# A change to a kernel

A Trainium2 kernel in raw Bass. Each change is traced through the code before it is run; then its result is given, and at the end why.

## The inputs

From the reference program:

~~~python
D_MODEL = 1024
BATCH = 1
SEQ = 256
DEPTH = 1
CHUNK = 64
N_META = 16
BLOCK = math.gcd(N_META, CHUNK)
N_MIXERS = 2
N_LAYERS_A = (DEPTH + N_MIXERS - 1) // N_MIXERS
N_LAYERS_B = DEPTH // N_MIXERS
EPS = 1e-6
D_FF = 2816
A_HEADS = 8
A_DK = D_MODEL // 2 // A_HEADS
A_DV = D_MODEL // A_HEADS
A_CONV = 4
A_QK = A_HEADS * A_DK
A_V = A_HEADS * A_DV
A_COLS = 2 * A_QK + 2 * A_V + 2 * A_HEADS
B_HEADS = 8
B_DK = 128
B_DV = D_MODEL // B_HEADS
B_F = B_HEADS * B_DK
B_I = B_HEADS * B_DV
B_COLS = 2 * B_F + 2 * B_I
DEPTH_2 = 2
N_A_LAYERS = DEPTH_2 // 2
N_B_LAYERS = DEPTH_2 - N_A_LAYERS
NEG_INF = -1e30
GDN_QK_HEADS = 8
GDN_V_HEADS = 16
GDN_HEAD_DIM = 128
GDN_QK_DIM = GDN_QK_HEADS * GDN_HEAD_DIM
GDN_V_DIM = GDN_V_HEADS * GDN_HEAD_DIM
GDN_CONV_DIM = 2 * GDN_QK_DIM + GDN_V_DIM
GDN_IN_DIM = GDN_CONV_DIM + GDN_V_DIM + 2 * GDN_V_HEADS
GDN_CONV_WIDTH = 4
GDN_CHUNK = 64
SWA_Q_HEADS = 16
SWA_KV_HEADS = 4
SWA_GROUP = SWA_Q_HEADS // SWA_KV_HEADS
SWA_WINDOW = 128
def setup_inputs(seed=0):
    out = dict(first_inputs(seed))
    for name, value in second_inputs(seed + 1).items():
        if name != "x":
            out[name + "_2"] = value
    return out
def setup_inputs(seed=0):
    import zlib
    import numpy as np
    out = dict(_drawn_inputs(seed))
    spreads = {}
    factors = {'a_conv_b': 3.451,
     'a_norm_w_2': 4.205,
     'a_out_norm_w_2': 6.774,
     'kv_norm_w_2': 8.0,
     'b_norm_w_2': 8.0,
     'b_sinks_2': 197.091,
     'ffn_norm_w_2': 4.184,
     'ffn_conv_b_2': 4.063,
     'final_norm_w_2': 22.533,
     'rel_bias_table_2': 3.201}
    for name, (base, spread) in spreads.items():
        noise = np.random.default_rng([zlib.crc32(name.encode()), seed]).standard_normal(out[name].shape)
        drawn = base * np.exp(spread * noise) if base else spread * noise
        out[name] = jnp.asarray(drawn.astype(out[name].dtype))
    for name, factor in factors.items():
        out[name] = (out[name] * factor).astype(out[name].dtype)
    return out
~~~

## The kernel

This version passes the check below. Parts that the changes do not touch are left out, as marked.

~~~python
from contextlib import ExitStack
import concourse.bass as bass
import numpy as np
from concourse import mybir
F32 = mybir.dt.float32
F32R = mybir.dt.float32r
ALU = mybir.AluOpType
ACT = mybir.ActivationFunctionType
AX = mybir.AxisListType
P = 128
D = 1024
DC = D // P
SEQ = 256
META = 16
TM = SEQ + META
FF = 2816
FC = FF // P
EPS = 1e-6
# ... lines 19 to 21 left out
GDN_V = 16
# ... lines 23 to 27 left out
SLOTS = 4
TILES = 8
MEMSETS = 6
VEC = {}
# ... lines 32 to 36 left out
    VEC[_name] = _at
    _at += _n
VECS = _at
C_ID, C_NEVER, C_HALF = 0, P, 2 * P
# ... lines 41 to 56 left out
class Steps:
    def __init__(self, sem, names):
        self.sem, self.names, self.at = sem, list(names), 0
    def prime(self, eng):
        eng.sem_inc(self.sem, len(self.names))
    def done(self, instruction, name):
        assert self.names[self.at % len(self.names)] == name, (self.names[self.at % len(self.names)], name)
        self.at += 1
        instruction.then_inc(self.sem, 1)
    def past(self, name):
        return self.sem, len(self.names) + self.names.index(name) + 1
    def wait(self, eng, it, name, back=0):
        n = len(self.names)
        eng.wait_ge(self.sem, (it + (1 - back)) * n + self.names.index(name) + 1)
class Stage:
    def __init__(self, name, weights, iters, units, banks, T, rhs, off=0, look=None, wide=None):
        self.name, self.weights, self.iters, self.units = name, weights, iters, units
        self.banks, self.T, self.rhs, self.off = banks, T, rhs, off
        self.look = look if look is not None else len(banks)
        self.groups = 1 + max(g for u in units for g, _ in u)
        self.first_k = {g: min(k for u in units for q, k in u if q == g) for g in range(self.groups)}
        self.last_k = {g: max(k for u in units for q, k in u if q == g) for g in range(self.groups)}
        self.unit_of = {g: max(n for n, u in enumerate(units) if any(q == g for q, _ in u)) for g in range(self.groups)}
# ... lines 80 to 86 left out
def whole(groups, ks=DC):
# ... lines 88 to 96 left out
def program(nc, a):
    with ExitStack() as ctx:
        def sem(name):
            return ctx.enter_context(nc.semaphore(name))
# ... lines 101 to 119 left out
        H = sb("H", [P, DC, TM])
        xreg_size = 2 * DC * TM * 4
        xreg = region(xreg_size)
        raw = [sb(f"raw{i}", [P, TILES, P]) for i in range(SLOTS)]
        WH = [sb(f"wh{i}", [P, TILES, P], F32R) for i in range(SLOTS)]
        WL = [sb(f"wl{i}", [P, TILES, P], F32R) for i in range(SLOTS)]
        vec = sb("vec", [P, VECS])
# ... lines 127 to 129 left out
        R = row("R")
        RC = row("RC", (P, 4))
        ACC = row("ACC")
        TP = [row(f"tp{i}", (P, 3 + TM)) for i in range(2)]
        scratch = sb("scratch", [P, 2])
# ... lines 135 to 143 left out
        SQB, CV, SG, PR, SC = (buf[i:i + 2] for i in range(0, 10, 2))
# ... lines 145 to 148 left out
        gains = {n: vec[:, VEC[n]:VEC[n] + DC] for n in ("g0", "g1", "g2", "g3", "g4", "g5", "ga", "gkv", "gb", "gf0",
                                                        "gf1", "gfin")}
        def v(name, i):
            return vec[:, VEC[name] + i:VEC[name] + i + 1] if isinstance(i, int) else vec[:, bass.ds(VEC[name] + i, 1)]
        ident = cst[:, C_ID:C_ID + P]
        eps = scratch[:, 0:1]
        bank = [ctx.enter_context(nc.psum_tensor(f"bank{i}", [P, 512], F32)) for i in range(8)]
        AH, AL = carve(big, big_size, AH=([P, FC, TM], F32R), AL=([P, FC, TM], F32R))
        YG, SQ = carve(ext, ext_size, YG=([P, DC, TM], F32), SQ=([P, DC, TM], F32))
# ... lines 158 to 162 left out
        X, A = (XH, XL), (AH, AL)
# ... lines 164 to 171 left out
        up1 = stage("up1", a["w_up1"], 11, up_units, [0, 1, 2, 3], TM, X, wide=[4, 5, 6, 7])
# ... lines 173 to 209 left out
        down4 = stage("down4", a["w_down4"], 4, down_units, [2, 3], SEQ, A)
        for st in stages:
            st.pool_lo = {3} if st in (up3, up4) else set()
        for s, t in zip(stages, stages[1:]):
            s.next = t
        stages[-1].next = None
        s_raw = [sem(f"s_raw{i}") for i in range(SLOTS)]
        s_hi = [sem(f"s_hi{i}") for i in range(SLOTS)]
# ... lines 218 to 225 stand in the diff
        s_h = sem("s_h")
        s_xh, s_xl = sem("s_xh"), sem("s_xl")
        s_sq, s_ss = sem("s_sq"), sem("s_ss")
# ... lines 229 to 235 stand in the diff
        def unit_done(eng, st, it, u):
            eng.wait_ge(s_pe[u % SLOTS], turn(st, it, u) + 2)
        def group_done(eng, st, it, g):
            unit_done(eng, st, it, len(st.units) - 1 if st.opening(it) else st.unit_of[g])
        def group(st, it, g):
            return st.g0 + it * st.groups + g
        def evacuated(eng, st, it, g):
            eng.wait_ge(s_ev, group(st, it, g) + 5)
        def warm(eng, func):
            eng.activation(scratch[:, 1:2], scratch[:, 0:1], func)
        def load_opening(eng, st, u):
            s = u % SLOTS
            eng.wait_ge(s_lo[s], turn(st, 0, u) + 1)
            eng.dma_start(raw[s][:, :, :].rearrange("p (g k) m -> p g k m", g=4),
                          st.weights[0].rearrange("p (g k) m -> p g k m", g=4)[:, :, 2 * u:2 * u + 2, :]
                          ).then_inc(s_raw[s], 16)
        def load_pairs(eng, st, u):
            s = u % SLOTS
            eng.wait_ge(s_lo[s], turn(st, 0, u) + 1)
            eng.dma_start(raw[s][:, :, :].rearrange("p (g k) m -> p g (k m)", g=2),
                          st.weights[u % 2].rearrange("p (g k) m -> p g (k m)", g=2)[:, :, 4 * (u // 2) * P:
                                                                                     4 * (u // 2 + 1) * P]
                          ).then_inc(s_raw[s], 16)
        def run_dma(eng):
            for st in stages:
# ... lines 261 to 268 left out
                if st is mqk:
                    for n in range(2 * SLOTS):
                        eng.wait_ge(s_lo[n % SLOTS], turn(st, n // SLOTS, n % SLOTS) + 1)
                        eng.dma_start(raw[n % SLOTS][:, :, :], st.weights[n % 2, :, n // 2 * DC:n // 2 * DC + DC, :]
                                      ).then_inc(s_raw[n % SLOTS], 16)
# ... lines 274 to 279 left out
                with eng.Fori(int(st.wide is not None), st.iters) as it:
                    for u, tiles in enumerate(st.units):
                        s, n = u % SLOTS, len(tiles)
                        eng.wait_ge(s_lo[s], turn(st, it, u) + 1)
                        eng.dma_start(raw[s][:, 0:n, :], st.weights[bass.ds(it, 1), :, st.at[u]:st.at[u] + n, :]
                                      .rearrange("i p n m -> p (i n) m")).then_inc(s_raw[s], 16)
        def split_hi(eng, st, it, u):
            s, n = u % SLOTS, len(st.units[u])
            k = turn(st, it, u)
            eng.wait_ge(s_raw[s], (k + 1) * 16)
            eng.wait_ge(s_pe[s], k + 1)
            eng.activation(WH[s][:, 0:n, :], raw[s][:, 0:n, :], ACT.Copy).then_inc(s_hi[s], 1)
        def split_lo(eng, st, it, u):
            s, n = u % SLOTS, len(st.units[u])
            eng.wait_ge(s_hi[s], turn(st, it, u) + 1)
            eng.tensor_tensor(WL[s][:, 0:n, :], raw[s][:, 0:n, :], WH[s][:, 0:n, :].bitcast(F32),
                              ALU.subtract).then_inc(s_lo[s], 1)
# ... lines 297 to 307 left out
        def walk(eng, kind, st, c, hooks):
            U = len(st.units)
            todo = order(c, kind)
            lags = [item[0] for item in todo if item != "split"]
            def opening():
# ... lines 313 to 316 left out
                for u in range(U):
                    for item in todo:
                        if item != "split" and u >= item[0]:
                            item[1](eng, 0, u - item[0])
            def body(it, last, first):
                for u in range(U):
                    n = u + SLOTS
                    if first and kind in ("dve", "pool") and u in hooks:
# ... lines 325 to 330 stand in the diff
                                split(eng, kind, st, it + 1, n - U)
                            elif st.next is not None:
# ... lines 333 to 338 stand in the diff
                            item[1](eng, it - 1, u - item[0] + U)
            start = 0
            if st.wide is not None:
                opening()
                start = 1
            elif st.iters > 1 and (hooks or max(lags) > 0):
                body(0, False, True)
                start = 1
            if st.iters - 1 > start:
                with eng.Fori(start, st.iters - 1) as it:
                    body(it, False, False)
            body(st.iters - 1, True, st.iters == 1)
            for u in range(U, U + max(lags)):
                for item in todo:
                    if item != "split" and u - item[0] < U:
                        item[1](eng, st.iters - 1, u - item[0])
# ... lines 355 to 365 stand in the diff
                        eng.matmul(out, WL[u][:, 2 * g + j, :], xh, start=False, stop=False)
                    eng.wait_ge(s_xl, n.x0 + k + 1)
                    for g in range(G):
                        mm = eng.matmul(bank[st.wide[g]][:, 0:T], WH[u][:, 2 * g + j, :], xl, start=False,
                                        stop=k == DC - 1)
                mm.then_inc(s_pe[u], 1)
        def psum(st, it, g):
            c0 = g % 2 * SEQ if st in (gout0, mout0, so0) else 0
            return bank[st.bank_of(it, g)][:, c0:c0 + st.T]
        def multiply_unit(eng, st, it, u, rhs_wait=None, ahead=False):
            (hi, lo), t0, T, s = st.rhs, st.off, st.T, u % SLOTS
            eng.wait_ge(s_lo[s], turn(st, it, u) + 2)
# ... lines 378 to 389 left out
        def keep_warm(eng, n):
            for _ in range(n):
                eng.matmul(bank[7][:, 0:P], mean[:, :], ones[:, :], start=True, stop=True)
        def multiply(eng, st, hooks=None, rhs_wait=None):
# ... lines 394 to 398 left out
            if st.wide is not None:
# ... lines 400 to 404 left out
                eng.wait_ge(s_cst, 16)
# ... lines 406 to 425 left out
        class Root(Norm):
# ... lines 427 to 430 left out
            def stat(self, eng):
                for i, t in enumerate(self.at):
                    mm = eng.matmul(self.col[:, i:i + 1], ACC[:, t:t + P], mean[:, 0:1], start=True, stop=True)
                mm.then_inc(s_st, 1)
            def root(self, eng):
                eng.wait_ge(s_st, self.i)
                eng.activation(RC[:, 0:len(self.at)], self.col, ACT.Sqrt, bias=eps, scale=1.0).then_inc(s_rt, 1)
            def inverse(self, eng):
                eng.wait_ge(s_rt, self.i)
                eng.reciprocal(RC[:, 0:len(self.at)], RC[:, 0:len(self.at)]).then_inc(s_rc, 1)
# ... lines 441 to 447 stand in the diff
        def norm_before(gain, T, h_from):
            o = Root(3, T)
            o.gain, o.T, o.off, o.h = gain, T, TM - T, h_from
            o.x0, n_x[0] = n_x[0], n_x[0] + DC
            o.sq, n_sq[0] = n_sq[0], n_sq[0] + DC
            o.ss, n_ss[0] = n_ss[0], n_ss[0] + DC - 1
            o.r, n_r[0] = n_r[0], n_r[0] + 1
            def high(eng, c):
                o.h(eng, c)
                eng.activation(XH[:, c, 0:T], H[:, c, o.off:TM], ACT.Identity, bias=0.0,
                               scale=gains[gain][:, c:c + 1]).then_inc(s_xh, 1)
            def square(eng, c):
                o.h(eng, c)
                eng.activation(SQ[:, c, 0:T], H[:, c, o.off:TM], ACT.Square).then_inc(s_sq, 1)
            def act(eng):
                for c in range(DC):
                    high(eng, c)
                    square(eng, c)
            def low(eng, c):
                o.h(eng, c)
                eng.wait_ge(s_xh, o.x0 + c + 1)
                eng.scalar_tensor_tensor(XL[:, c, 0:T], H[:, c, o.off:TM], gains[gain][:, c:c + 1],
                                         XH[:, c, 0:T].bitcast(F32), ALU.mult, ALU.subtract).then_inc(s_xl, 1)
            def add(eng, c):
                if c == 0:
                    return
                eng.wait_ge(s_sq, o.sq + c + 1)
                if c > 1:
                    eng.wait_ge(s_ss, o.ss + c - 1)
                eng.tensor_tensor(ACC[:, 0:T], (SQ[:, 0, 0:T] if c == 1 else ACC[:, 0:T]), SQ[:, c, 0:T],
                                  ALU.add).then_inc(s_ss, 1)
            def pe(eng):
                eng.wait_ge(s_ss, o.ss + DC - 1)
                o.stat(eng)
            def copy(eng):
                o.spread_done(eng)
                eng.activation(R[:, 0:T], bank[3][:, 0:T], ACT.Copy).then_inc(s_r, 1)
            def rstd(eng):
                o.root(eng)
                copy(eng)
            o.copy = copy
            o.high, o.square, o.act, o.low, o.add, o.pe, o.rstd = high, square, act, low, add, pe, rstd
            o.ready = lambda eng: eng.wait_ge(s_r, o.r + 1)
            return o
        def norm_streamed(st, which=0):
# ... lines 493 to 495 left out
            def pe(eng):
                st.dv.wait(eng, st.iters - 1, st.acc_last)
                o.stat(eng)
            def rstd(eng):
                o.root(eng)
                o.spread_done(eng)
                eng.activation(R[:, 0:T], bank[4][:, 0:T], ACT.Copy).then_inc(s_r, 1)
            o.pe, o.rstd = pe, rstd
            o.rhs = lambda eng, i=which: lambda k: st.dv.wait(eng, k // G, f"low{i}_{k % G}")
            o.ready = lambda eng: eng.wait_ge(s_r, o.r + 1)
            return o
        def norm_after(st, T):
# ... lines 508 to 511 left out
            def pe(eng):
                st.dv.wait(eng, st.iters - 1, st.acc_last)
                o.stat(eng)
            def dve(eng, follow):
                o.inverse(eng)
                o.spread_done(eng)
                for c in range(DC + 2):
                    if c < DC:
                        eng.tensor_tensor(YG[:, c, 0:T], YG[:, c, 0:T], bank[3][:, 0:T], ALU.mult).then_inc(s_tmp, 1)
                        eng.wait_ge(s_tmp, o.t0 + c + 1)
                        eng.tensor_tensor(H[:, c, off:TM], H[:, c, off:TM], YG[:, c, 0:T], ALU.add).then_inc(s_h, 1)
# ... lines 523 to 527 left out
            o.chunk = lambda eng, c: eng.wait_ge(s_h, o.h0 + c + 1)
            return o
        primed = []
        def steps(kind, name, names):
            s = Steps(sem(f"{kind}_{name}"), names)
            primed.append((kind, s))
            return s
        def leave(st, it, g, ins):
            ins.then_inc(s_ev, 1)
        class UpSteps:
# ... lines 538 to 547 left out
            def scale(self, eng, it, u):
# ... lines 549 to 566 left out
            def high(self, eng, it, u):
                b, T = u // 2, self.st.T
                if u % 2:
                    self.prods.wait(eng, it, f"prod{b}")
                    self.highs.done(eng.activation(AH[:, bass.ds(it * 2 + b, 1), 0:T], PR[b][:, 0:T].unsqueeze(1),
                                                   ACT.Copy), f"high{b}")
            def low(self, eng, it, u):
                b, T, j = u // 2, self.st.T, it * 2 + u // 2
                if u % 2:
                    self.highs.wait(eng, it, f"high{b}")
                    self.lows.done(eng.tensor_tensor(AL[:, bass.ds(j, 1), 0:T], PR[b][:, 0:T].unsqueeze(1),
                                                     AH[:, bass.ds(j, 1), 0:T].bitcast(F32), ALU.subtract), f"low{b}")
            def rhs_wait(self, eng):
                def wait(k):
                    if k == 0:
                        self.lows.wait(eng, self.st.iters - 3, "low1")
                    elif k >= FC - 4:
                        self.lows.wait(eng, k // 2, f"low{k % 2}")
                return wait
        class ConvUpSteps(UpSteps):
# ... lines 587 to 599 left out
            def scale(self, eng, it, u):
# ... lines 601 to 603 left out
                self.taps.wait(eng, it, f"tap0_{(u - 2) % 4}", back=int(u < 2))
# ... lines 605 to 609 left out
            def tap2(self, eng, it, u):
                m, T = it * 4 + u, self.st.T
                evacuated(eng, self.st, it, u)
                if u % 2 == 0:
                    self.silus.wait(eng, it, f"silu{u // 2}", back=1)
                self.tap2s.done(eng.activation(self.dst(u), TP[u % 2][:, 3:3 + T], ACT.Identity,
                                               bias=v(self.bias, m), scale=v(self.w, m + 88)), f"tap2_{u}")
# ... lines 617 to 636 left out
        class NormedSteps:
# ... lines 638 to 644 left out
            def before(self, eng):
                eng.memset(ACC[:, :], 0.0).then_inc(s_ms, 1)
                n_ms[0] += 1
                eng.wait_ge(s_ms, n_ms[0])
            def dve(self, eng, it, u):
                st, T = self.st, self.st.T
                for g in range(self.G):
                    if st.unit_of[g] == u:
                        m = it * self.G + g + self.m0
                        self.ac.wait(eng, it, f"sq{g | 1 if st is mout0 else g}")
# ... lines 655 to 657 left out
                        self.dv.wait(eng, it, f"acc{(g - 1) % self.G}", back=int(g == 0))
                        self.dv.done(eng.tensor_tensor(ACC[:, 0:T], ACC[:, 0:T], SQB[g % 2][:, 0:T], ALU.add),
                                     f"acc{g}")
            def act(self, eng, it, u):
                st, T = self.st, self.st.T
                for g in range(self.G):
                    if st.unit_of[g] == u:
                        group_done(eng, st, it, g)
                        self.dv.wait(eng, it, f"acc{(g - 2) % self.G}", back=int(g < 2))
                        self.ac.done(eng.activation(SQB[g % 2][:, 0:T], psum(st, it, g), ACT.Square),
                                     f"sq{g}")
            def pool(self, eng, it, u):
                pass
        class AddSteps:
            def __init__(self, st, norms, m0=0):
                self.st, self.norms, self.m0 = st, norms, m0
                G = self.G = st.groups
                n = range(len(norms))
                self.dv = steps("dve", st.name, [x for g in range(G) for x in ([f"low{i}_{g}" for i in n]
                                                                               + [f"acc{g}"])])
                self.ac = steps("act", st.name, [x for g in range(G) for x in ([f"high{i}_{g}" for i in n]
                                                                               + [f"sq{g}"])])
                st.dv, st.acc_last = self.dv, f"acc{G - 1}"
            def before(self, eng):
                eng.memset(ACC[:, :], 0.0).then_inc(s_ms, 1)
# ... lines 683 to 704 stand in the diff
                    if st.unit_of[g] != u:
                        continue
                    m = it * self.G + g + self.m0
                    h = H[:, bass.ds(m, 1), META:TM]
                    self.dv.wait(eng, it, f"acc{(g - 2) % self.G}", back=int(g < 2))
                    evacuated(eng, st, it, g)
                    for i, (gain, hi, lo) in enumerate(self.norms):
                        self.ac.done(eng.activation(hi[:, bass.ds(m, 1), 0:T], h, ACT.Identity, bias=0.0,
                                                    scale=v(gain, m)), f"high{i}_{g}")
                    self.ac.done(eng.activation(SQB[g % 2][:, 0:T].unsqueeze(1), h, ACT.Square), f"sq{g}")
            def pool(self, eng, it, u):
                pass
        class ConvSteps:
# ... lines 718 to 725 left out
            def scale(self, eng, it, u):
# ... lines 727 to 729 left out
                self.taps.wait(eng, it, f"tap0_{(u - 2) % 4}", back=int(u < 2))
# ... lines 731 to 733 left out
            def tap3(self, eng, it, u):
                m, T = it * 4 + u + self.m0, self.st.T
                evacuated(eng, self.st, it, u)
                self.silus.wait(eng, it, f"silu{u}", back=1)
                self.tap3s.done(eng.activation(CONV[u][:, 0:T], TP[u % 2][:, 3:3 + T], ACT.Identity,
                                               bias=v(self.bias, m) if self.bias else 0.0,
                                               scale=v(self.w, m + 3 * self.M)), f"tap3_{u}")
            def tap(self, eng, it, u):
                m, T, dst = it * 4 + u + self.m0, self.st.T, CONV[u][:, 0:self.st.T]
                self.tap3s.wait(eng, it, f"tap3_{u}")
                for t in (2, 1, 0):
                    self.taps.done(eng.scalar_tensor_tensor(dst, TP[u % 2][:, t:t + T], v(self.w, m + t * self.M), dst,
                                                            ALU.mult, ALU.add), f"tap{t}_{u}")
                    if t:
                        self.taps.wait(eng, it, f"tap{t}_{u}")
# ... lines 749 to 753 left out
        class ScaleSteps:
# ... lines 755 to 759 left out
            def scale(self, eng, it, u):
# ... lines 761 to 778 left out
        class MGateSteps:
            def __init__(self, st, norm):
# ... lines 781 to 783 left out
                self.ms, self.mb = sem("dma_mgate_out"), sem("dma_mgate_in")
# ... lines 785 to 799 left out
            def dve_rest(self, eng):
                d, ac = self.dv, self.ac
                ac.wait(eng, 0, "ln")
# ... lines 803 to 813 left out
            def act(self, eng):
                d, ac = self.dv, self.ac
                d.wait(eng, 0, "bf")
                ac.done(eng.activation(G1[:, :], GF[:, :], ACT.Abs), "abs")
                ac.wait(eng, 0, "abs")
                ac.done(eng.activation(G2[:, :], G1[:, :], ACT.Exp, scale=-1.0), "exp")
                ac.wait(eng, 0, "exp")
                ac.done(eng.activation(G2[:, :], G2[:, :], ACT.Ln, bias=1.0), "ln")
            def act_rest(self, eng):
                self.dv.wait(eng, 0, "nm")
                self.ac.done(eng.activation(G1[:, :], G1[:, :], ACT.Exp, scale=-1.0), "enm")
            def pool(self, eng):
                self.dv.wait(eng, 0, "negM")
# ... lines 827 to 831 left out
                eng.dma_start(ACM[:, :], mx_d[1, :, 0:META]).then_inc(self.mb, 16)
                eng.dma_start(NMB[:, :, :], mx_d[0, :, META:TM].partition_broadcast(P)).then_inc(self.mb, 16)
# ... lines 834 to 845 left out
        class MCore:
# ... lines 847 to 887 left out
            def act(self, eng):
# ... lines 889 to 945 left out
                def yt(h):
                    eng.wait_ge(*V.past(f"dc{h}"))
                    for n in two:
                        ins = eng.activation(DB[:, h, n * P:(n + 1) * P], bank[HB[h]][:, n * E1:n * E1 + P], ACT.Identity,
                                             bias=0.0, scale=DD[:, h, n:n + 1])
# ... lines 951 to 1052 left out
            def dve(self, eng):
# ... lines 1054 to 1072 left out
                        V.done(eng.scalar_tensor_tensor(dst[:, s:TM], self.out(j)[:, 0:TM - s], v("acw", m + t * 8),
                                                        dst[:, s:TM], ALU.mult, ALU.add), f"tap{j}_{t}")
# ... lines 1075 to 1080 left out
                def bias():
# ... lines 1082 to 1088 left out
                def wa(j):
# ... lines 1090 to 1092 left out
                    for i in two:
                        ins = eng.scalar_tensor_tensor(DA[i][r, :], bank[5][r, 0:SEQ], cst[r, C_HALF + i:C_HALF + i + 1],
# ... lines 1095 to 1238 left out
            def pe(self, eng):
                A, V, T, G = self.A, self.V, self.T, self.G
                def quarter(n):
# ... lines 1242 to 1254 left out
                    for i in (2 * q, 2 * q + 1):
# ... lines 1256 to 1260 left out
                        first, last = k == st.first_k[g], k == st.last_k[g]
                        if st is mout0:
                            first, last = first and g % 2 == 0, last and g % 2 == 1
# ... lines 1264 to 1305 left out
                def s(h):
                    j, h0 = h // 2, 64 * (h % 2)
# ... lines 1308 to 1389 left out
        class GGateSteps:
# ... lines 1391 to 1408 left out
            def dve_rest(self, eng, it=0):
                d, ac = self.dv, self.ac
# ... lines 1411 to 1422 left out
            def act(self, eng, it=0):
                d, ac = self.dv, self.ac
                ac.done(eng.activation(dE[:, 0:1], vec[0:GDN_V, VEC["dn"]:VEC["dn"] + 1], ACT.Exp), "ea")
                d.wait(eng, it, "b")
                ac.done(eng.activation(dB[:, :], dB[:, :], ACT.Exp, scale=-1.0), "eb")
                d.wait(eng, it, "x")
                ac.done(eng.activation(d1[:, :], dA[:, :], ACT.Abs), "abs")
                ac.wait(eng, it, "abs")
                ac.done(eng.activation(d2[:, :], d1[:, :], ACT.Exp, scale=-1.0), "exp")
                ac.wait(eng, it, "exp")
                ac.done(eng.activation(d2[:, :], d2[:, :], ACT.Ln, bias=1.0), "ln")
# ... lines 1434 to 1459 left out
        U, = carve(ext + 32768, 16384, gU=([P, GDN_V, 2, P], F32))
# ... lines 1461 to 1479 left out
        class GCore:
# ... lines 1481 to 1545 left out
            def act(self, eng):
# ... lines 1547 to 1567 left out
                def sq(g):
# ... lines 1569 to 1580 left out
                def ln(g):
                    b = (2, 4)[g % 2]
                    for i in (0, 1):
                        eng.wait_ge(*T.past(f"ss{g}_{i}"))
                        A.done(eng.activation(RT[:, 4 * g + 2 * i:4 * g + 2 * i + 2, :], quad(bank[b + i][:, :], 2), ACT.Ln,
                                              bias=eps), f"ln{g}_{i}")
# ... lines 1587 to 1832 left out
            def dve(self, eng):
# ... lines 1834 to 1876 left out
                def masked(g, x, dst, name):
                    b = (2, 4)[g % 2]
                    for n in two:
                        gram = bank[b + n][:, :].rearrange("p (i x c) -> p i x c", i=2, x=2)[:, :, x, :]
                        ins = eng.tensor_tensor(
# ... lines 1882 to 1935 left out
                def kd(g):
                    eng.wait_ge(*T.past(f"p1k_{g}"))
                    for i in two:
                        h = slice(4 * g + 2 * i, 4 * g + 2 * i + 2)
                        ins = eng.tensor_tensor(KD[g][:, 2 * i:2 * i + 2, :],
# ... lines 1941 to 1947 left out
                def e4(g):
# ... lines 1949 to 1953 left out
                    for h in four:
                        ins = eng.scalar_tensor_tensor(r[:, h, :], bank[HOP[g][1]][:, h * P:(h + 1) * P],
# ... lines 1956 to 1965 left out
                def yo(g):
                    eng.wait_ge(*T.past(f"sp{g}"))
                    eng.wait_ge(*V.past(f"yz{g}"))
                    for i in two:
                        o = dVT[:, 4 * g + 2 * i:4 * g + 2 * i + 2, :]
                        ins = eng.scalar_tensor_tensor(o, o, v("onw", 0), quad(bank[HOP[g][i]][:, :], 2), ALU.mult, ALU.mult)
# ... lines 1972 to 2141 left out
            def pool(self, eng):
# ... lines 2143 to 2147 left out
                def em(g):
# ... lines 2149 to 2152 left out
                    for n in two:
                        ins = eng.tensor_tensor(EA[g % 2][:, n, :, :], GCB[:, 4 * g:4 * g + 4, n * P:(n + 1) * P],
# ... lines 2155 to 2239 left out
            def pe(self, eng):
                A, V, T, G = self.A, self.V, self.T, self.G
                def quarter(h):
# ... lines 2243 to 2254 left out
                    for i in (2 * q, 2 * q + 1):
# ... lines 2256 to 2260 left out
                        first, last = k == st.first_k[g], k == st.last_k[g]
                        if st is gout0:
                            first, last = first and g % 2 == 0, last and g % 2 == 1
# ... lines 2264 to 2499 left out
        class KVSteps:
# ... lines 2501 to 2503 left out
            def dve(self, eng, it, u):
# ... lines 2505 to 2509 left out
                if u < 2:
                    for g in two:
                        for half in two:
                            ins = eng.tensor_tensor(sKD[64 * half:64 * half + 64, 2 * u + g, :],
# ... lines 2514 to 2517 left out
            def act(self, eng, it, u):
                pass
# ... lines 2520 to 2536 left out
        class SCore:
# ... lines 2538 to 2774 left out
            def pe(self, eng):
                A, V, T, G = self.A, self.V, self.T, self.G
                def quarter(n):
# ... lines 2778 to 2780 left out
                    if q == 0:
                        eng.wait_ge(s_lo[s], turn(st, it, u) + 2)
# ... lines 2783 to 2792 left out
                    for i in (2 * q, 2 * q + 1):
                        g, k = st.units[u][i]
                        if j == 0:
                            down3.dv.wait(eng, k // 2, f"low1_{k % 2}")
                        xh, xl = hi[:, k, 0:SEQ], lo[:, k, 0:SEQ]
                        out = psum(so0, 0, g) if st is so0 else bank[j % 2][:, 0:SEQ]
                        first, last = k == st.first_k[g], k == st.last_k[g]
                        if st is so0:
                            first, last = first and g % 2 == 0, last and g % 2 == 1
# ... lines 2802 to 2896 left out
                o(5)
                pt(14)
                d(38, 39)
                pt(15)
                d(39, 40)
                o(6)
# ... lines 2903 to 2909 stand in the diff
        c_down1 = NormedSteps(down1, "g1", 0.5)
        a1 = norm_after(down1, TM)
        n2 = norm_before("g2", TM, a1.chunk)
        mv.norm = n2
        c_mg = MGateSteps(mgate, n2)
        c_mv = ScaleSteps(mv, n2, lambda m: VT[:, bass.ds(m, 1), :])
        core1 = MCore(c_mg, n2)
        c_mout0 = NormedSteps(mout0, "g3", 1.0)
        c_mout1 = NormedSteps(mout1, "g3", 1.0, 4)
# ... lines 2919 to 2932 left out
        def rhs7(eng):
            def wait(k):
                if k < 4:
                    c_gout0.dv.wait(eng, 0, f"low0_{k}")
                else:
                    c_gout1.dv.wait(eng, (k - 4) // 2, f"low0_{k % 2}")
# ... lines 2939 to 2947 left out
        def rhs9(eng):
            def wait(k):
                if k < 4:
                    c_so0.dv.wait(eng, 0, f"low0_{k}")
                else:
                    c_so1.dv.wait(eng, 0, f"low0_{k - 4}")
# ... lines 2954 to 2956 left out
        n10 = norm_streamed(down4)
        def prime(eng, kind):
            for k, s in primed:
                if k == kind:
                    s.prime(eng)
        def walk_all(eng, kind):
# ... lines 2963 to 2966 left out
            def normed(st, c, after, before):
                if kind == "dve":
                    c.before(eng)
                if kind == "act":
                    warm(eng, ACT.Sqrt)
                go(st, c)
                if kind == "act":
                    after.root(eng)
# ... lines 2975 to 2987 stand in the diff
                if kind == "dve":
                    n1.add(eng, c)
            go(up1, c_up1, act={"act": n1.rstd}, dve={"dve": n1.inverse})
            normed(down1, c_down1, a1, n2)
            if kind == "pool":
                pool_onehot(eng)
            for u in range(SLOTS):
                split(eng, kind, mv, 1, u)
            if kind == "act":
                n2.rstd(eng)
            if kind == "dve":
                n2.inverse(eng)
                for u in range(SLOTS):
                    c_mv.scale(eng, 0, u)
            core(core1)
            if kind == "dve":
                c_mout0.before(eng)
# ... lines 3005 to 3013 stand in the diff
                n4.act(eng)
            if kind == "dve":
                a3.dve(eng, n4)
            if kind == "dve":
                eng.wait_ge(s_bias, 16)
            go(up2, c_up2, act={"act": n4.rstd}, dve={"dve": n4.inverse})
# ... lines 3020 to 3035 left out
            if kind == "dve":
# ... lines 3037 to 3041 left out
                for u in range(SLOTS):
                    c_gz0.scale(eng, 0, u)
            core(core2)
            if kind == "dve":
                c_gout0.before(eng)
                c_gout0.dve(eng, 0, 6)
# ... lines 3048 to 3057 stand in the diff
            go(skv, c_kv, act={0: n8.rstd}, dve={0: n8.inverse})
            core(core3)
            if kind == "dve":
                c_so0.before(eng)
# ... lines 3062 to 3123 stand in the diff
            prime(eng, "pe")
            for s in range(SLOTS):
                eng.sem_inc(s_pe[s], 1)
            eng.wait_ge(s_ms, MEMSETS)
            multiply(eng, up1)
            multiply(eng, down1, None, c_up1.rhs_wait(eng))
            keep_warm(eng, 5)
# ... lines 3131 to 3137 stand in the diff
            for u in range(SLOTS):
                multiply_unit(eng, mout1, 0, u, ahead=u < 2)
            keep_warm(eng, 5)
# ... lines 3141 to 3154 stand in the diff
            for u in (1, 2, 3):
                multiply_unit(eng, ggate, 0, u, ahead=True)
            n6.spread(eng)
            multiply_unit(eng, gz1, 0, 0, ahead=True)
            multiply_unit(eng, gz1, 0, 1, ahead=True)
            evacuated(eng, ggate, 0, 0)
            multiply_unit(eng, gz1, 0, 2, ahead=True)
            n6.ready(eng)
# ... lines 3163 to 3167 left out
            multiply(eng, up3, {1: n7.pe, 2: n7.spread}, rhs7(eng))
            multiply(eng, down3, None, c_up3.rhs_wait(eng))
            multiply(eng, skv, {1: n8.pe, 2: n8.spread}, n8.rhs(eng))
            core3.pe(eng)
            for u in range(SLOTS):
                multiply_unit(eng, so1, 0, u, ahead=True)
            multiply(eng, up4, {1: n9.pe, 2: n9.spread}, rhs9(eng))
# ... lines 3175 to 3180 stand in the diff
def _bodies(tiles, groups):
    m, p, k, f = tiles.shape
    return np.ascontiguousarray(tiles.reshape(m // groups, groups, p, k, f).transpose(0, 2, 1, 3, 4)
                                .reshape(m // groups, p, groups * k, f))
def _pairs(w):
    t = _tiles(w)
    return _bodies(t.reshape(2, FC, *t.shape[1:]).transpose(1, 0, 2, 3, 4).reshape(t.shape), 4)
# ... lines 3188 to 3203 left out
def kernel(**inputs):
# ... lines 3205 to 3214 left out
    vecs = {"acw": _col(i["a_conv_w"][0]), "acb": _col(i["a_conv_b"][0]), "dcw": _col(gdn_cw),
# ... lines 3216 to 3228 left out
    h0 = np.concatenate([i["meta_tokens"], i["x"][0]], axis=0).T.reshape(DC, P, TM).transpose(1, 0, 2)
# ... lines 3230 to 3253 left out
~~~

## The check

Each version is built for the chip and then run in the instruction-level simulator with its race detector on. The run must end, and the outputs must be finite and agree with the reference within bounds. A version can fail by a data race, a semaphore race, a deadlock, NaN or inf, wrong values, a read of memory that it has not written, or a refusal by the build. The simulator fills memory that was never written with NaN and refuses most reads of bytes that still belong to an earlier tile.

## Change 1, to the kernel above

~~~diff
--- before.py
+++ after.py
@@ -218,8 +218,9 @@
         s_lo = [sem(f"s_lo{i}") for i in range(SLOTS)]
         s_pe = [sem(f"s_pe{i}") for i in range(SLOTS)]
         s_ev = sem("s_ev")
-        s_in, s_cst = sem("s_in"), sem("s_cst")
-        s_h0 = [sem(f"s_h0_{i}") for i in range(DC // 2)]
+        s_in, s_in2, s_cst = sem("s_in"), sem("s_in2"), sem("s_cst")
+        s_first, s_first_hi, s_first_lo = sem("s_first"), sem("s_first_hi"), sem("s_first_lo")
+        s_h0 = [sem(f"s_h0_{i}") for i in range(1 + DC // 2)]
         s_ms = sem("s_ms")
         s_rel, s_bias = sem("s_rel"), sem("s_bias")
         s_bias_pe, s_bias_dve = sem("s_bias_pe"), sem("s_bias_dve")
@@ -229,7 +230,8 @@
         s_st = sem("s_st")
         s_rt, s_rc, s_sp, s_r = sem("s_rt"), sem("s_rc"), sem("s_sp"), sem("s_r")
         s_tmp = sem("s_tmp")
-        s_fin, s_out = sem("s_fin"), sem("s_out")
+        s_fin, s_fin2, s_tail, s_out = sem("s_fin"), sem("s_fin2"), sem("s_tail"), sem("s_out")
+        s_sp2, s_r2 = sem("s_sp2"), sem("s_r2")
         LO_POOL = {3}
         def turn(st, it, u):
             return it * (len(st.units) // SLOTS) + (st.u0 + u) // SLOTS
@@ -325,6 +327,8 @@
                         hooks[u](eng)
                     for item in todo:
                         if item == "split":
+                            if last and u == U - 1 and kind == "act" and isinstance(c, NormedSteps):
+                                c.act(eng, it, u)
                             if n < U:
                                 split(eng, kind, st, it, n)
                             elif not last:
@@ -333,6 +337,8 @@
                                 split(eng, kind, st.next, 0, n - U)
                             if first and kind == "act" and u in hooks:
                                 hooks[u](eng)
+                        elif last and u == U - 1 and kind == "act" and isinstance(c, NormedSteps):
+                            pass
                         elif u >= item[0]:
                             item[1](eng, it, u - item[0])
                         elif not first:
@@ -355,11 +361,16 @@
         def multiply_opening(eng, st, n):
             (hi, lo), T, G = st.rhs, st.T, st.groups
             for u in range(SLOTS):
-                eng.wait_ge(s_lo[u], turn(st, 0, u) + 2)
+                if st is up1 and u == 0:
+                    eng.wait_ge(s_first_lo, 1)
+                else:
+                    eng.wait_ge(s_lo[u], turn(st, 0, u) + 2)
                 for j in (0, 1):
                     k = 2 * u + j
                     xh, xl = hi[:, k, 0:T], lo[:, k, 0:T]
                     eng.wait_ge(s_xh, n.x0 + k + 1)
+                    if st is up1 and k == 1:
+                        eng.wait_ge(s_lo[u], turn(st, 0, u) + 2)
                     for g in range(G):
                         out = bank[st.wide[g]][:, 0:T]
                         eng.matmul(out, WH[u][:, 2 * g + j, :], xh, start=k == 0, stop=False)
@@ -441,7 +452,7 @@
             def spread(self, eng):
                 eng.wait_ge(s_rc, self.i)
                 for i, t in enumerate(self.at):
-                    mm = eng.matmul(self.b[:, t:t + P], RC[:, i:i + 1].to_broadcast([P, P]), ident, start=True, stop=True)
+                    mm = eng.transpose(self.b[:, t:t + P], RC[:, i:i + 1].to_broadcast([P, P]), ident)
                 mm.then_inc(s_sp, 1)
             def spread_done(self, eng):
                 eng.wait_ge(s_sp, self.i)
@@ -683,22 +694,29 @@
                 n_ms[0] += 1
                 eng.wait_ge(s_ms, n_ms[0])
             def dve(self, eng, it, u):
-                st, T = self.st, self.st.T
-                for g in range(self.G):
-                    if st.unit_of[g] != u:
-                        continue
-                    m = it * self.G + g + self.m0
-                    h = H[:, bass.ds(m, 1), META:TM]
-                    group_done(eng, st, it, g)
-                    leave(st, it, g, eng.tensor_tensor(h, psum(st, it, g).unsqueeze(1), h, ALU.add))
-                    for i, (gain, hi, lo) in enumerate(self.norms):
-                        self.ac.wait(eng, it, f"high{i}_{g}")
-                        self.dv.done(eng.scalar_tensor_tensor(lo[:, bass.ds(m, 1), 0:T], h, v(gain, m),
-                                                              hi[:, bass.ds(m, 1), 0:T].bitcast(F32), ALU.mult,
-                                                              ALU.subtract), f"low{i}_{g}")
-                    self.ac.wait(eng, it, f"sq{g}")
-                    self.dv.wait(eng, it, f"acc{(g - 1) % self.G}", back=int(g == 0))
-                    self.dv.done(eng.tensor_tensor(ACC[:, 0:T], ACC[:, 0:T], SQB[g % 2][:, 0:T], ALU.add), f"acc{g}")
+                groups = [g for g in range(self.G) if self.st.unit_of[g] == u]
+                for n, g in enumerate(groups):
+                    if n == 0:
+                        self.add(eng, it, g)
+                    if n + 1 < len(groups):
+                        self.add(eng, it, groups[n + 1])
+                    self.rest(eng, it, g)
+            def place(self, it, g):
+                return H[:, bass.ds(it * self.G + g + self.m0, 1), META:TM]
+            def add(self, eng, it, g):
+                st, h = self.st, self.place(it, g)
+                group_done(eng, st, it, g)
+                leave(st, it, g, eng.tensor_tensor(h, psum(st, it, g).unsqueeze(1), h, ALU.add))
+            def rest(self, eng, it, g):
+                m, T, h = it * self.G + g + self.m0, self.st.T, self.place(it, g)
+                for i, (gain, hi, lo) in enumerate(self.norms):
+                    self.ac.wait(eng, it, f"high{i}_{g}")
+                    self.dv.done(eng.scalar_tensor_tensor(lo[:, bass.ds(m, 1), 0:T], h, v(gain, m),
+                                                          hi[:, bass.ds(m, 1), 0:T].bitcast(F32), ALU.mult,
+                                                          ALU.subtract), f"low{i}_{g}")
+                self.ac.wait(eng, it, f"sq{g}")
+                self.dv.wait(eng, it, f"acc{(g - 1) % self.G}", back=int(g == 0))
+                self.dv.done(eng.tensor_tensor(ACC[:, 0:T], ACC[:, 0:T], SQB[g % 2][:, 0:T], ALU.add), f"acc{g}")
             def act(self, eng, it, u):
                 st, T = self.st, self.st.T
                 for g in range(self.G):
@@ -2903,7 +2921,7 @@
                 o(7)
                 d(40, 48)
         def loaded(eng, c=None):
-            eng.wait_ge(s_h0[c // 2], 16)
+            eng.wait_ge(s_h0[DC // 2 if c == 0 else c // 2], 16)
         n1 = norm_before("g0", TM, loaded)
         up1.norm = n1
         c_up1 = UpSteps(up1, n1)
@@ -2975,13 +2993,31 @@
                     before.act(eng)
                 if kind == "dve":
                     after.dve(eng, before)
-            for u in range(SLOTS):
+            if kind == "act":
+                n1.high(eng, 0)
+                eng.wait_ge(s_first, 16)
+                eng.activation(WH[0][:, 0:TILES:2, :], raw[0][:, 0:TILES:2, :], ACT.Copy).then_inc(s_first_hi, 1)
+                n1.high(eng, 1)
+                eng.wait_ge(s_raw[0], 16)
+                eng.activation(WH[0][:, 1:TILES:2, :], raw[0][:, 1:TILES:2, :], ACT.Copy).then_inc(s_hi[0], 1)
+            if kind == "dve":
+                n1.low(eng, 0)
+                eng.wait_ge(s_first_hi, 1)
+                eng.tensor_tensor(WL[0][:, 0:TILES:2, :], raw[0][:, 0:TILES:2, :], WH[0][:, 0:TILES:2, :].bitcast(F32),
+                                  ALU.subtract).then_inc(s_first_lo, 1)
+                n1.low(eng, 1)
+                eng.wait_ge(s_hi[0], 1)
+                eng.tensor_tensor(WL[0][:, 1:TILES:2, :], raw[0][:, 1:TILES:2, :], WH[0][:, 1:TILES:2, :].bitcast(F32),
+                                  ALU.subtract).then_inc(s_lo[0], 1)
+            for u in range(1, SLOTS):
                 for c in (2 * u, 2 * u + 1):
                     if kind == "act":
                         n1.high(eng, c)
                     if kind == "dve":
                         n1.low(eng, c)
                 split(eng, kind, stages[0], 0, u)
+            if kind in ("act", "dve"):
+                eng.wait_ge(s_in2, 16)
             for c in range(DC):
                 if kind == "act":
                     n1.square(eng, c)
@@ -3005,9 +3041,9 @@
                 c_mout0.dve(eng, 0, 3)
                 c_mout0.dv.wait(eng, 0, "acc3")
             if kind == "act":
-                warm(eng, ACT.Sqrt)
                 c_mout0.act(eng, 0, 3)
                 c_mout0.dv.wait(eng, 0, "acc3")
+                warm(eng, ACT.Sqrt)
             go(mout1, c_mout1)
             if kind == "act":
                 a3.root(eng)
@@ -3048,10 +3084,10 @@
                 c_gout0.dve(eng, 0, 7)
                 c_gout0.dv.wait(eng, 0, "acc3")
             if kind == "act":
-                warm(eng, ACT.Sqrt)
                 c_gout0.act(eng, 0, 6)
                 c_gout0.act(eng, 0, 7)
                 c_gout0.dv.wait(eng, 0, "acc3")
+                warm(eng, ACT.Sqrt)
             go(gout1, c_gout1)
             go(up3, c_up3, act={0: n7.rstd}, dve={0: n7.inverse}, pool={u: c_kv.load_bias(u) for u in range(SLOTS)})
             added(down3, c_down3)
@@ -3062,62 +3098,81 @@
                 c_so0.dve(eng, 0, 3)
                 c_so0.dv.wait(eng, 0, "acc3")
             if kind == "act":
-                warm(eng, ACT.Sqrt)
                 c_so0.act(eng, 0, 3)
                 c_so0.dv.wait(eng, 0, "acc3")
+                warm(eng, ACT.Sqrt)
             go(so1, c_so1)
             go(up4, c_up4, act={0: n9.rstd}, dve={0: n9.inverse})
             added(down4, c_down4)
             if kind == "act":
+                for c in (DC - 2, DC - 1):
+                    evacuated(eng, down4, down4.iters - 1, 1)
+                    eng.activation(YG[:, c, 0:SEQ], H[:, c, META:TM], ACT.Identity, bias=0.0,
+                                   scale=gains["gfin"][:, c:c + 1]).then_inc(s_tail, 1)
                 n10.root(eng)
+                eng.wait_ge(s_sp2, 1)
+                eng.activation(R[:, 0:SEQ], bank[6][:, 0:SEQ], ACT.Copy).then_inc(s_r2, 1)
             if kind == "dve":
                 n10.inverse(eng)
                 n10.spread_done(eng)
-                for c in range(DC):
+                for c in range(DC - 2):
                     eng.scalar_tensor_tensor(H[:, c, META:TM], H[:, c, META:TM], gains["gfin"][:, c:c + 1],
                                              bank[4][:, 0:SEQ], ALU.mult, ALU.mult).then_inc(s_fin, 1)
+            if kind == "pool":
+                eng.wait_ge(s_r2, 1)
+                for c in (DC - 2, DC - 1):
+                    eng.wait_ge(s_tail, c + 3 - DC)
+                    eng.tensor_tensor(YG[:, c, 0:SEQ], YG[:, c, 0:SEQ], R[:, 0:SEQ], ALU.mult).then_inc(s_fin2, 1)
         block = ctx.enter_context(nc.Block())
         @block.sync
         def _(eng):
-            for u in range(SLOTS):
+            eng.dma_start(H[:, 0:1, :], a["h0"][:, 0:1, :]).then_inc(s_h0[DC // 2], 16)
+            w0 = up1.weights[0].rearrange("p (g k) m -> p g k m", g=4)
+            eng.dma_start(raw[0][:, 0:TILES:2, :], w0[:, :, 0, :]).then_inc(s_first, 16)
+            eng.dma_start(H[:, 1:2, :], a["h0"][:, 1:2, :]).then_inc(s_h0[0], 16)
+            eng.dma_start(raw[0][:, 1:TILES:2, :], w0[:, :, 1, :]).then_inc(s_raw[0], 16)
+            for u in range(1, SLOTS):
                 eng.dma_start(H[:, 2 * u:2 * u + 2, :], a["h0"][:, 2 * u:2 * u + 2, :]).then_inc(s_h0[u], 16)
                 load_opening(eng, up1, u)
             run_dma(eng)
-            for c in range(0, DC, 2):
+            for c in range(0, DC - 2, 2):
                 eng.wait_ge(s_fin, c + 2)
                 eng.dma_start(a["out"][:, c:c + 2, :], H[:, c:c + 2, META:TM]).then_inc(s_out, 16)
+            eng.wait_ge(s_fin2, 2)
+            eng.dma_start(a["out"][:, DC - 2:DC, :], YG[:, DC - 2:DC, 0:SEQ]).then_inc(s_out, 16)
             eng.wait_ge(s_out, 16 * DC // 2)
         @block.gpsimd
         def _(eng):
+            for s in LO_POOL:
+                eng.sem_inc(s_lo[s], 1)
             prime(eng, "pool")
             eng.wait_ge(s_h0[DC // 2 - 1], 16)
+            eng.dma_start(vec[:, VEC["acw"]:VECS], a["vecs"][:, VEC["acw"]:VECS]).then_inc(s_in2, 16)
             eng.dma_start(cst[:, :], a["consts"]).then_inc(s_cst, 16)
             eng.dma_start(rel[0:BUCKETS, :], a["rel_table"]).then_inc(s_rel, 16)
-            for s in LO_POOL:
-                eng.sem_inc(s_lo[s], 1)
+            eng.wait_ge(s_in2, 16)
             walk_all(eng, "pool")
         @block.scalar
         def _(eng):
             n = VEC["acw"]
             eng.dma_start(vec[:, 0:n], a["vecs"][:, 0:n]).then_inc(s_in, 16)
-            eng.dma_start(vec[:, n:VECS], a["vecs"][:, n:VECS]).then_inc(s_in, 16)
             prime(eng, "act")
-            eng.wait_ge(s_in, 32)
+            eng.wait_ge(s_in, 16)
             eng.wait_ge(s_ms, MEMSETS)
             walk_all(eng, "act")
         @block.vector
         def _(eng):
-            prime(eng, "dve")
-            eng.memset(scratch[:, :], EPS).then_inc(s_ms, 1)
             for s in set(range(SLOTS)) - LO_POOL:
                 eng.sem_inc(s_lo[s], 1)
+            eng.memset(scratch[:, :], EPS).then_inc(s_ms, 1)
+            prime(eng, "dve")
             eng.sem_inc(s_ev, 4)
             eng.memset(ones[:, :], 1.0).then_inc(s_ms, 1)
             eng.memset(mean[:, :], 1.0 / D).then_inc(s_ms, 1)
             for t in TP:
                 eng.memset(t[:, 0:3], 0.0).then_inc(s_ms, 1)
             eng.memset(rel[BUCKETS:BUCKETS + 1, :], NEG).then_inc(s_ms, 1)
-            eng.wait_ge(s_in, 32)
+            eng.wait_ge(s_in, 16)
             walk_all(eng, "dve")
         @block.tensor
         def _(eng):
@@ -3131,7 +3186,7 @@
             a1.pe(eng)
             keep_warm(eng, 1)
             a1.spread(eng)
-            keep_warm(eng, 6)
+            keep_warm(eng, 3)
             multiply(eng, mv)
             multiply(eng, mgate)
             core1.pe(eng)
@@ -3141,14 +3196,14 @@
             a3.pe(eng)
             keep_warm(eng, 1)
             a3.spread(eng)
-            keep_warm(eng, 6)
+            keep_warm(eng, 3)
             multiply(eng, up2)
             multiply(eng, down2, None, c_up2.rhs_wait(eng))
             keep_warm(eng, 5)
             a5.pe(eng)
             keep_warm(eng, 1)
             a5.spread(eng)
-            keep_warm(eng, 6)
+            keep_warm(eng, 3)
             multiply_opening(eng, gz0, n6)
             multiply_unit(eng, ggate, 0, 0, ahead=True)
             n6.pe(eng)
@@ -3175,6 +3230,9 @@
             multiply(eng, down4, None, c_up4.rhs_wait(eng))
             n10.pe(eng)
             n10.spread(eng)
+            for i, t in enumerate((0, P)):
+                mm = eng.transpose(bank[6][:, t:t + P], RC[:, i:i + 1].to_broadcast([P, P]), ident)
+            mm.then_inc(s_sp2, 1)
 def _tiles(w):
     k, m = w.shape
     return w.reshape(k // P, P, m // P, P).transpose(2, 1, 0, 3)
~~~

### Trace

**Step 1. Inventory.**
- Semaphores: new `s_in2`, `s_first`, `s_first_hi`, `s_first_lo`, `s_fin2`, `s_tail`, `s_sp2`, `s_r2`, and a fifth `s_h0`.
- `walk`: on act, for `NormedSteps`, the last unit's `c.act` moves ahead of the split.
- `multiply_opening`: `up1` unit 0 waits in two halves.
- `spread`: `matmul` becomes `transpose`, written into `self.b`.
- `AddSteps.dve`: the next group's add moves ahead of the current group's rest.
- `loaded`: chunk 0 maps to `s_h0[4]`.
- Opening: slot 0 is split by even and odd tiles; `s_in2` is awaited later.
- `warm` moves three times; `keep_warm` 6 becomes 3 three times.
- Tail: chunks 6 and 7 go through `YG`, `R`, `bank[6]` and pool.
- Prologues: the DMAs and `sem_inc` calls are reordered.

**Step 2. Semaphore count.** Nine semaphores are added, against the 256 on the core, of which some are reserved. The existing total cannot be formed, since many `steps(...)` calls are left out. This stays a small unclosed risk.

**Step 3. Hoisted `c.act`.** The users are `down1`, `mout1` and, by the `a5` calls, probably `down2`. At the last trip with u = U-1, act runs `c.act(it, U-1)`, then `split_hi` for unit 3 of the next stage. Can this deadlock? `group_done` needs PE to finish unit U-1, whose weights were split four units earlier, so PE does not need the delayed split. `c.act` also waits on `acc{(g-2)%G}`. With G = 2 that is `back=1`, the previous trip. With G = 4 and one group per unit, g = 3 waits on acc1, which DVE issues for unit 1. Could DVE be stuck on `s_hi[3]`? Slot 3 low halves belong to pool (`LO_POOL = {3}`), except in `up3` and `up4`, which follow none of these stages. DVE is therefore free. The skipped item would lose work if the act lag were above 0; `order` is left out, so that is not settled on the page.

**Step 4. `multiply_opening`.** For u = 0, k = 0, PE waits `s_first_lo >= 1`, `s_xh >= 1`, then `s_xl >= 1`. It reads `WH[0]` and `WL[0]` at tiles 2g+0 = 0, 2, 4, 6, exactly those covered by `0:TILES:2`. At k = 1 it waits `s_lo[0] >= 2` before tiles 1, 3, 5, 7. `s_lo[0]` is 1 from the DVE prologue and 2 from the odd subtract. Both increments come from DVE in order, so no other increment can satisfy this wait.

**Step 5. Slot 0 loads.** The old load put source k = 2u+j of group g into raw tile 2g+j. The new ones put `w0[:, :, 0, :]` in the even tiles and `w0[:, :, 1, :]` in the odd ones, shape [P,4,P] on both sides. Each has its own semaphore, so the warning about two in-flight DMAs sharing one semaphore does not bite. Dropping the `s_lo[0]` wait is harmless because nothing used `raw[0]` before. The reload in `run_dma` waits `s_lo[0] >= 2`. The odd subtract comes after the even one on strict-FIFO VectorE, and DVE has waited `s_first_hi` and `s_hi[0]`, so ACT's reads are covered too. `s_hi[0]` is 1 after turn 0, as `split_hi` would leave it. Omitting the `s_pe[0] >= 1` wait is safe: the next `split_hi` needs 2, one from the prologue and one from the opening's last matmul.

**Step 6. H chunks.** Chunk 0 increments `s_h0[4]`, chunk 1 `s_h0[0]`, and chunks 2u and 2u+1 increment `s_h0[u]` for u = 1..3. `loaded` gives 4, 0, 1, 1, 2, 2, 3, 3. ACT and DVE both pass all of them, so later writes to H are ordered.

**Step 7. Prologue cycle.** Sync's `load_opening` needs `s_lo[1..3] >= 1`. DVE now increments 1 and 2 first, and pool increments 3 before it waits on `s_h0[3]`. The DMA behind `s_h0[3]` precedes the wait on `s_lo[3]`. Pool then loads the second part of `vec`; ACT and DVE need it only at `s_in2`, after the opening splits. Pool's unit 3 split waits for its `s_in2`, which depends on nothing downstream. There is no cycle. The memsets are scratch, ones, mean, two TP and rel, six as before.

**Step 8. Early `vec` reads.** Before `s_in2`, only `gains["g0"]` is read, in `high` and `low`. It must lie below `VEC["acw"]`. The order of `VEC` is in left-out lines; the split point at `acw` suggests that the gains come first. All named later users run after the `s_in2` waits on ACT, DVE and pool.

**Step 9. `transpose`.** The old product gave out[m,n] = RC[n]; in.T @ identity gives the same value. An fp32 transpose writes fp32 to PSUM, which is legal. The pair-writing hazard concerns 1- and 2-byte elements only. `ident` is loaded under `s_cst`, which PE awaits within `multiply` as before. Overlapping column windows in one bank are overwritten by equal values. Nothing accumulates there.

**Step 10. `AddSteps`.** With groups [0,1] in one unit the order is add0, add1, rest0, rest1. Three groups would give add0, add1, rest0, add2, rest1, rest2. Each group is added once and `s_ev` rises in group order. `add` touches neither `dv` nor `ac`, so the name assertions in `done` still see low, acc, low, acc. Is there a cycle with act, which waits acc(g-2)? For g = 2, acc0 comes in rest0, which waits on ACT only for `high0` and `sq0`, and act can issue those after add0. The two H chunks are distinct. The early read of the second PSUM group follows its own `group_done`.

**Step 11. `warm` and `keep_warm`.** `warm` writes only `scratch[:, 1:2]` on ACT. `Square` and `Identity` ahead of it need no Sqrt set. `keep_warm` writes `bank[7]` only, and no wait counts it.

**Step 12. Tail on ACT.** `evacuated(down4, 3, 1)` asks for g0+7+5 = g0+12. `s_ev` starts at 4 and the eighth group lifts it to exactly that, so H chunks 6 and 7 are final. DVE's last loop now ends at c = 5, so it never rewrites them. YG lives in `ext`; its earlier users end before down4 as far as the printed lines show, and down4 multiplies from `A` in `big`.

**Step 13. Tail on PE, ACT and pool.** `n10.spread` waits `s_rc`, so RC is valid for the second pair of transposes. `bank[6]` differs from DVE's `bank[4]`, so there is no collision. Older readers of `bank[6]` end before the up4 lows that down4's `rhs_wait` requires. ACT copies 256 columns to `R` after `s_sp2`; the old readers of R belong to up4. Pool waits `s_r2`, then `s_tail >= 1` and 2. Its operands YG and R are all SBUF, which is legal for GpSimd.

**Step 14. Output.** Sync waits `s_fin` 2, 4, 6 and DVE supplies six. It then waits `s_fin2 >= 2`. Four DMAs give 64 = 16*8//2, and each chunk is written once, with chunks 6 and 7 equal to H*gfin*rstd.

**Step 15. Weighing.** No printed line fails. What remains is hidden: the act lag in `order`, the place of `g0` in `VEC`, and the semaphore total. The riskiest new access is pool's read of `R`, which is closed by `eng.wait_ge(s_r2, 1)`. Next is PE's early read of half of slot 0, closed by `s_first_lo`. The forecast is a pass.

Verdict before the run: it passes the check (chance of passing: 84 in 100).

### Result

The version passed the check. It also gave the right result on a Trainium2 chip.

## Why change 1 passed

A near version failed with a data race:

~~~text
PsumBankConflict: PSUM bank conflict (core 0): Activation READ(bank4) and the earlier DVE READ(bank4) both use PSUM bank 4, partitions 0-31, and nothing orders them: the earlier instruction is DVE instruction #1664 and engine Activation is only synchronized with DVE instructions through #1658.
[cut]
~~~

From that version to this one:

~~~diff
--- before.py
+++ after.py
@@ -232,4 +232,5 @@
         s_tmp = sem("s_tmp")
         s_fin, s_fin2, s_tail, s_out = sem("s_fin"), sem("s_fin2"), sem("s_tail"), sem("s_out")
+        s_sp2, s_r2 = sem("s_sp2"), sem("s_r2")
         LO_POOL = {3}
         def turn(st, it, u):
@@ -3109,5 +3110,7 @@
                     eng.activation(YG[:, c, 0:SEQ], H[:, c, META:TM], ACT.Identity, bias=0.0,
                                    scale=gains["gfin"][:, c:c + 1]).then_inc(s_tail, 1)
-                n10.rstd(eng)
+                n10.root(eng)
+                eng.wait_ge(s_sp2, 1)
+                eng.activation(R[:, 0:SEQ], bank[6][:, 0:SEQ], ACT.Copy).then_inc(s_r2, 1)
             if kind == "dve":
                 n10.inverse(eng)
@@ -3117,5 +3120,5 @@
                                              bank[4][:, 0:SEQ], ALU.mult, ALU.mult).then_inc(s_fin, 1)
             if kind == "pool":
-                n10.ready(eng)
+                eng.wait_ge(s_r2, 1)
                 for c in (DC - 2, DC - 1):
                     eng.wait_ge(s_tail, c + 3 - DC)
@@ -3228,4 +3231,7 @@
             n10.pe(eng)
             n10.spread(eng)
+            for i, t in enumerate((0, P)):
+                mm = eng.transpose(bank[6][:, t:t + P], RC[:, i:i + 1].to_broadcast([P, P]), ident)
+            mm.then_inc(s_sp2, 1)
 def _tiles(w):
     k, m = w.shape
~~~

The easiest place to break is the last norm, where two engines need the same broadcast 1/rms at the same time. DVE runs `n10.spread_done(eng)` and then reads `bank[4][:, 0:SEQ]` in six `scalar_tensor_tensor` instructions. The near version had ACT run `n10.rstd(eng)`, which after `o.spread_done(eng)` copies `bank[4][:, 0:T]` into `R`. Both engines wait for the same spread and neither waits for the other. The message says exactly this: an Activation READ of bank 4 against a DVE READ, unordered, with ACT synchronized with DVE only through #1658 while the read is #1664.

In this version PE repeats the transposes into `bank[6]` and signals `s_sp2`. ACT does `n10.root(eng)`, `eng.wait_ge(s_sp2, 1)` and copies `bank[6][:, 0:SEQ]`. Pool waits `s_r2`. The two readers now use different banks, so no order between them is needed.

The deciding rule, that two engines reading one bank and quadrant collide even read against read, stands in the message and in the Trainium skill's PSUM page. That page measures it on trn2 as an error with mostly wrong data, so the near version would likely do harm on a chip (not run).

The trace in hindsight. The forecast was right. Step 13 decided it: "`bank[6]` differs from DVE's `bank[4]`, so there is no collision", with `s_sp2` ordering PE before ACT. Step 15 ranks pool's read of `R` as riskiest, while the near run failed on the bank. Step 3 gives slot 3 low halves to pool "except in `up3` and `up4`", and step 7 speaks of pool's unit 3 split in the opening. The body of `split` is left out, and a printed line, `st.pool_lo = {3} if st in (up3, up4) else set()`, points the other way, to pool taking slot 3 through `split` in just those two stages. Step 3's finding of no deadlock does not need that claim, because the `acc` values that ACT waits for come from an earlier trip or unit of DVE. Step 2 (semaphore total), step 3 (act lag in `order`, the `down2` user), step 8 (place of `g0` in `VEC`), step 12 (earlier users of `YG`) and step 13 (older readers of `bank[6]` and `R`) rested on left-out lines. The pass settles that the build accepts the semaphore total and that the checker found no fault in the others.

To carry over. When a change gives a second engine its own read of a PSUM result, check which bank each reader uses and whether a wait orders them, because two unordered reads of one bank and quadrant already collide.
